# A change to a kernel

A Trainium2 kernel in raw Bass. Each change is traced through the code before it is run; then its result is given, and at the end why.

## The inputs

From the reference program:

~~~python
D_MODEL = 1024
BATCH = 1
SEQ = 512
DEPTH = 2
A_HEADS = 8
A_HEAD_DIM = 64
IDX_HEADS = 8
IDX_DIM = 64
TOPK_MAX = 256
B_HEADS = 8
Q_RANK = 256
KV_RANK = 128
NOPE_DIM = 64
ROPE_DIM = 32
V_DIM = 64
ROPE_THETA = 10000.0
NUM_BUCKETS = 32
MAX_DISTANCE = 128
D_FF = 2816
CONV_WIDTH = 3
Q_BLOCK = 128
LN_EPS = 1e-5
RMS_EPS = 1e-6
DEEPNORM_ALPHA = (2 * DEPTH) ** 0.25
DEEPNORM_BETA = (8 * DEPTH) ** -0.25
A_WIDTH = A_HEADS * A_HEAD_DIM
B_WIDTH = B_HEADS * V_DIM
SPLIT_SIZES = (A_WIDTH, A_WIDTH, A_WIDTH, IDX_HEADS * IDX_DIM, IDX_DIM, IDX_HEADS,
               Q_RANK, KV_RANK, ROPE_DIM, D_MODEL, D_MODEL)
IN_WIDTH = sum(SPLIT_SIZES)
CHUNK = 64
N_A_LAYERS = DEPTH // 2
N_B_LAYERS = DEPTH - N_A_LAYERS
RET_HEADS = 8
RET_QK_DIM = D_MODEL // RET_HEADS
RET_V_DIM = 2 * RET_QK_DIM
RET_QK_WIDTH = RET_HEADS * RET_QK_DIM
RET_WIDTH = RET_HEADS * RET_V_DIM
RET_IN_WIDTH = 2 * RET_QK_WIDTH + 2 * RET_WIDTH
DIFF_HEADS = 8
DIFF_V_DIM = 2 * DIFF_HEAD_DIM
EPS = 1e-6
def setup_inputs(seed=0):
    out = dict(first_inputs(seed))
    for name, value in second_inputs(seed + 1).items():
        if name != "x":
            out[name + "_2"] = value
    return out
def setup_inputs(seed=0):
    import zlib
    import numpy as np
    out = dict(_drawn_inputs(seed))
    spreads = {}
    factors = {'rel_bias': 8.0,
     'b_ada': 4.835,
     'q_norm_g': 8.0,
     'kv_norm_g': 8.0,
     'conv_b': 8.0,
     'kv_norm_2': 3.154,
     'lam_q2_2': 25.488,
     'lam_k2_2': 200.0,
     'sub_norm_b_2': 119.314,
     'lam_k1_2': 4.104}
    for name, (base, spread) in spreads.items():
        noise = np.random.default_rng([zlib.crc32(name.encode()), seed]).standard_normal(out[name].shape)
        drawn = base * np.exp(spread * noise) if base else spread * noise
        out[name] = jnp.asarray(drawn.astype(out[name].dtype))
    for name, factor in factors.items():
        out[name] = (out[name] * factor).astype(out[name].dtype)
    return out
~~~

## The kernel

This version passes the check below. Parts that the changes do not touch are left out, as marked.

~~~python
import math
from contextlib import ExitStack
import numpy as np
import concourse.bass as bass
from concourse import mybir
fp32 = mybir.dt.float32
fp32r = mybir.dt.float32r
bf16 = mybir.dt.bfloat16
i32 = mybir.dt.int32
ALU = mybir.AluOpType
ACT = mybir.ActivationFunctionType
P = 128
D = 1024
S = 512
DEPTH = 2
KD = D // P
NB = S // P
H = 8
HD = 64
# ... lines 20 to 27 left out
LAMBDA_INIT = 0.8 - 0.6 * math.exp(-0.3 * 1)
LN_EPS, RMS_EPS = 1e-5, 1e-6
SLOT = 2048
GSLOT = 11 * P
KB = 1024
# ... lines 33 to 37 left out
SLOT2_Q, SLOT2_V, SLOT2_GATE, SLOT2_OUTA, SLOT2_K2, SLOT2_V2, SLOT2_Q2, SLOT2_G2, SLOT2_OUTB, SLOTS2 = (
    0, 8, 16, 24, 32, 36, 40, 44, 48, 52)
TILE2_Q, TILE2_V, TILE2_GATE, TILE2_OUTA, TILE2_K2, TILE2_V2, TILE2_Q2, TILE2_G2, TILE2_OUTB, TILES2 = (
# ... lines 41 to 43 left out
Q_PRE, Q_POST, Q_KVN, Q_SUB, Q_LAM, NP2 = 0, 16, 32, 40, 41, 41 + 256
C_ID, C_ONE, C_MEAN, C_TRI, C_INV, C_SGN, C_LNE, C_RMSE, C_SEL, C_HALF, C_HOT, C_THR, NC = (
# ... lines 46 to 69 left out
    for at, half in ((D_RC, 64), (D_DC, 32)):
# ... lines 71 to 74 left out
    for at, half in ((D_SW1, 64), (D_SW2, 32)):
# ... lines 76 to 83 left out
def build(nc, a):
    ctx = ExitStack()
    with ctx:
        base = -(-nc.sbuf_base // 64) * 64
        def sb(name, shape, at, dt=fp32):
            return nc.alloc_sbuf_tensor_at(name, shape, dt, offset=base + int(at))
        def sem(name):
            return ctx.enter_context(nc.semaphore(name))
        x = sb("x", [P, KD, S], 0)
        w_raw = [sb(f"w_raw{i}", [P, SLOT], (16 + 8 * i) * KB) for i in range(2)]
        w_hi = [sb(f"w_hi{i}", [P, SLOT], (32 + 8 * i) * KB, fp32r) for i in range(2)]
        w_lo = [sb(f"w_lo{i}", [P, SLOT], (48 + 8 * i) * KB, fp32r) for i in range(2)]
        h_hi = sb("h_hi", [P, KD, S], 64 * KB, fp32r)
        h_lo = sb("h_lo", [P, KD, S], 80 * KB, fp32r)
        at = 96 * KB
        fixed = {}
        def keep(name, cols, dt=fp32):
            nonlocal at
            fixed[name] = sb(name, [P, cols], at, dt)
            at += -(-cols * 4 // 32) * 32
            return fixed[name]
        ck = keep("ck", C_SEL)
        rope = keep("rope", 2 * S)
# ... lines 107 to 109 left out
        par2 = keep("par2", NP2)
        mod = [keep(f"mod{i}", 48) for i in range(DEPTH)]
        csilu = keep("csilu", 8)
        iw_tok = keep("iw_tok", 32)
        nmax = keep("nmax", 64)
        esum = keep("esum", 64)
        rsum = keep("rsum", 64)
        top8 = keep("top8", 8)
        small = keep("small", 32)
# ... lines 119 to 124 stand in the diff
        ln_eps, rms_eps = ck[:, C_LNE:C_LNE + 1], ck[:, C_RMSE:C_RMSE + 1]
        gates = sb("gates", [P, KD, S], 109 * KB)
        gates_b = sb("gates_b", [P, KD, S], 141 * KB)
# ... lines 128 to 158 left out
        ht = [sb(f"ht{i}", [P, S], (187 + 2 * i) * KB) for i in range(2)]
        sq = [sb(f"sq{i}", [P, S], (191 + 2 * i) * KB) for i in range(2)]
        rstd = sb("rstd", [P, S], 195 * KB)
# ... lines 162 to 172 left out
        wb = [sb(f"wb{i}", [P, 2, 32], 157 * KB + 128 * i, bf16) for i in range(3)]
# ... lines 174 to 200 left out
        y2 = sb("y2", [P, KD, S], 141 * KB)
        rt2 = [sb(f"rt2{i}", [P, S], (201 + 2 * i) * KB) for i in range(2)]
        sqp = [sb(f"sqp{i}", [P, S], (64 + 2 * i) * KB) for i in range(2)]
        rstdp = sb("rstdp", [P, S], 68 * KB)
# ... lines 205 to 218 stand in the diff
        pos_loaded = sem("pos_loaded")
        w_full = [sem(f"w_full{i}") for i in range(2)]
        w_hi_done = sem("w_hi_done")
        w_ready = sem("w_ready")
        tile_done = sem("tile_done")
        tile_evac = sem("tile_evac")
# ... lines 225 to 247 left out
        h_ready = sem("h_ready")
# ... lines 249 to 265 left out
        logit = sem("logit")
# ... lines 267 to 270 left out
        o_evac = sem("o_evac")
        yt_done = sem("yt_done")
# ... lines 273 to 285 left out
        sq_ready = sem("sq_ready")
        sq_used = sem("sq_used")
# ... lines 288 to 300 left out
        x_ready = sem("x_ready")
# ... lines 302 to 318 left out
        r_var = sem("r_var")
        r_std = sem("r_std")
# ... lines 321 to 323 left out
        ry_mul = sem("ry_mul")
        ry_hi = sem("ry_hi")
        ry_lo = sem("ry_lo")
        lam_ready = sem("lam_ready")
        lam_exp = sem("lam_exp")
        wd_ready = sem("wd_ready")
# ... lines 330 to 335 stand in the diff
        def tdone(l, t):
            return TILE_PRE + l * TILES + t + 1
        def slot_no(l, m):
            return l * SLOTS + m
        def hidx(l, which):
            return 2 * l + which
        units = [(i, h) for i in range(NB) for h in range(H)]
        NU = len(units)
# ... lines 344 to 365 left out
        BIAS_BANKS = (2, 3, 6, 7)
# ... lines 367 to 369 left out
        def _(sp):
            sp.dma_start(posi[:, :], a["pos"]).then_inc(pos_loaded, 16)
            sp.dma_start(qposi[:, :], a["qpos"]).then_inc(pos_loaded, 16)
            sp.dma_start(selc[:, :], a["consts"][:, C_SEL:NC]).then_inc(loaded, 16)
# ... lines 374 to 467 left out
            sp.wait_ge(std_done, 2 * DEPTH)
            sp.dma_start(rope[:, :], tab[:, D_RC:D_DC]).then_inc(tab_loaded, 16)
            sp.dma_start(mean_w, tab[:, D_SW1:D_SW2]).then_inc(tab_loaded, 16)
            sp.wait_ge(x_ready, KD * 2 * DEPTH)
            for h in range(2):
                sp.dma_start(decay_first[h][:, :], tab[:, D_DEC + h * S:D_DEC + (h + 1) * S]).then_inc(dec0_loaded, 16)
            weights_loop(2, 2, SLOT2_OUTA, ws, 2)
            sp.wait_ge(tile_done, tdone(2, TILE2_OUTA - 1))
            sp.dma_start(decay[:, :, :], tab[:, D_DEC + 2 * S:ND].rearrange("p (h s) -> p h s", h=H - 2)
                         ).then_inc(dec_loaded, 16)
            sp.wait_ge(qk_ready, 2 + 16)
            sp.dma_start(rope[:, :], tab[:, D_DC:D_SW1]).then_inc(tab_loaded, 16)
# ... lines 480 to 489 stand in the diff
                for at in range(0, cols, 512):
                    part = slice(at, min(at + 512, cols))
                    ins = nc.gpsimd.tensor_tensor(w_lo[r][:, part], w_raw[r][:, part], w_hi[r][:, part].bitcast(fp32),
                                                  ALU.subtract)
                ins.then_inc(w_ready, 1)
            def lo(n, cols=SLOT):
                pool.wait_ge(w_hi_done, n + 1)
                lo_parts(n % 2, cols)
            def lo_loop(first, count, cols):
                with pool.Fori(0, count // 2) as it:
                    for s in range(2):
                        pool.wait_ge(w_hi_done, it * 2 + (first + s + 1))
                        lo_parts((first + s) % 2, cols)
            def norm_sub(l, which):
# ... lines 504 to 506 left out
                for f in range(3, KD):
                    if f == KD - 1:
                        pool.wait_ge(sq_used, KD * (k + 1))
                    nc.gpsimd.tensor_tensor(x[:, f, :], x[:, f, :], ht[0][:, :], ALU.subtract).then_inc(zs_ready, 1)
# ... lines 511 to 516 left out
            for l in range(DEPTH):
# ... lines 518 to 521 left out
                pool.wait_ge(w_ready, n + SLOT_UKV + 1)
# ... lines 523 to 530 left out
                lo(n + SLOT_UP + 1)
                lo_loop(n + SLOT_UP + 2, SLOT_DOWN - SLOT_UP - 2, SLOT)
                lo_loop(n + SLOT_DOWN, SLOTS - SLOT_DOWN, GSLOT)
                lo(n + SLOTS)
                norm_sub(l, 1)
                lo(n + SLOTS + 1)
            lo_loop(slot_no(2, 2), SLOT2_OUTA, SLOT)
            for U in range(NB * H):
                h, i = divmod(U, NB)
# ... lines 540 to 553 stand in the diff
                pe.wait_ge(w_ready, slot_no(l, m) + 1)
            def wait_bank(l, t, nbanks=4):
                pe.wait_ge(tile_evac, tdone(l, t - nbanks))
            def mm3(out, w, cols, xh, xl, first, last):
                nc.tensor.matmul(out, w[0][:, cols], xh, start=first, stop=False)
                nc.tensor.matmul(out, w[0][:, cols], xl, start=False, stop=False)
                return nc.tensor.matmul(out, w[1][:, cols], xh, start=False, stop=last)
            def split(l, m):
                r = slot_no(l, m) % 2
                return w_hi[r], w_lo[r]
            def tile(out, w, at, xh, xl, ks, k0=0, first=True, last=True):
                for k in range(ks):
                    ins = mm3(out, w, slice(at + k * P, at + (k + 1) * P), xh[:, k0 + k, :], xl[:, k0 + k, :],
                              first and k == 0, last and k == ks - 1)
                return ins
            def tiles_loop(l, m, t, slots, after_slot=None):
                n = slot_no(l, m)
                with pe.Fori(0, slots // 2) as it:
                    for s in range(2):
                        pe.wait_ge(w_ready, it * 2 + (n + s + 1))
                        for q in range(2):
                            tt = t + 2 * s + q
                            pe.wait_ge(tile_evac, it * 4 + tdone(l, tt - 4))
                            tile(banks[tt % 4][:, :], split(l, m + s), q * D, h_hi, h_lo, KD).then_inc(tile_done, 1)
# ... lines 578 to 584 left out
            def ada_group(first, halves, late, bank):
                pe.wait_ge(ada_used, 2 * (first + halves))
                part = first % 12 - 4 if first % 12 else 0
# ... lines 588 to 595 left out
            def bias_unit(i, G):
                n = (i + 1) * P
                bank = banks[BIAS_BANKS[G % 4]]
# ... lines 599 to 607 left out
            def ada_slot(k):
                half, s = divmod(k, 2)
# ... lines 610 to 702 left out
            def stat(w, bank, src, f, first=0):
                return nc.tensor.matmul(banks[bank][:, :], w, src, start=(f == first), stop=(f == KD - 1))
# ... lines 705 to 716 left out
            def norm_stats(l, which, f):
# ... lines 718 to 722 left out
                elif f == 7:
# ... lines 724 to 729 left out
                    for b in range(NB):
                        ins = nc.tensor.matmul(banks[6][:, b * P:(b + 1) * P], ln_tok[:, 8 + b:9 + b].broadcast_to([P, P]),
                                               ident, start=True, stop=True)
# ... lines 733 to 951 left out
            def squares(e):
                for f in range(KD):
                    pe.wait_ge(sq_ready, KD * (2 * DEPTH + e) + f + 1)
                    stat(ones, 4, sq[f % 2][:, :], f).then_inc(sq_used, 1)
# ... lines 956 to 978 left out
            def ret_transpose(U):
                pe.wait_ge(on_ready, U + 1)
                if U >= 2:
                    pe.wait_ge(ry_mul, U - 1)
# ... lines 983 to 996 left out
            pe.wait_ge(ry_lo, NB * H)
            def out_a(f, it=0):
                pe.wait_ge(w_ready, it * 2 + (slot_no(2, SLOT2_OUTA + f) + 1))
                pe.wait_ge(tile_evac, it * 2 + tdone(2, TILE2_OUTA + f - 2))
                tile(banks[f % 2][:, :], split(2, SLOT2_OUTA + f % 2), 0, y_hi, y_lo, 16).then_inc(tile_done, 1)
            e0 = KD * (2 * DEPTH + 1)
            out_a(0)
            out_a(1)
            pe.wait_ge(sq_ready, e0 + 1)
            stat(ones, 4, sqp[0][:, :], 0).then_inc(sq_used, 1)
            with pe.Fori(0, 3) as it:
                for q in range(2):
                    out_a(2 + q, it)
                    pe.wait_ge(sq_ready, it * 2 + (e0 + 2 + q))
                    nc.tensor.matmul(banks[4][:, :], ones, sqp[(1 + q) % 2][:, :], start=False, stop=False
# ... lines 1012 to 1018 stand in the diff
            def gate_step(tt, k):
                m, t = SLOT2_G2 + tt // 2, TILE2_G2 + tt
# ... lines 1021 to 1023 left out
                ins = mm3(banks[2 + tt % 2][:, :], split(2, m), slice((tt % 2) * D + k * P, (tt % 2) * D + (k + 1) * P),
                          h_hi[:, k, :], h_lo[:, k, :], k == 0, k == KD - 1)
                if k == KD - 1:
                    ins.then_inc(tile_done, 1)
            for k in range(KD):
# ... lines 1029 to 1035 stand in the diff
                    for c in range(2):
                        if t:
                            pe.wait_ge(logit, UB + 2 * (t - 1) + c + 1)
                        rows = slice(c * HD, (c + 1) * HD)
                        nc.tensor.matmul(banks[4 + c][:, 0:n], q2[rows, h, i * P:(i + 1) * P], k2[rows, h, 0:n],
                                         start=True, stop=True).then_inc(s_done, 1)
                if 2 <= t <= NU + 1:
# ... lines 1043 to 1045 left out
                    if u >= 2:
                        pe.wait_ge(pt_evac, UB + u - 1)
# ... lines 1048 to 1051 left out
                if 3 <= t <= NU + 2:
                    u = t - 3
                    i, h = units[u]
                    pe.wait_ge(pt_evac, UB + u + 1)
                    if u >= 2:
                        pe.wait_ge(o_evac, UB + u - 1)
                    for b in range(i + 1):
                        ins = nc.tensor.matmul(banks[u % 2][:, 0:P], PT2[u % 2][:, b * P:(b + 1) * P],
                                               v2[:, b, h * P:(h + 1) * P], start=(b == 0), stop=(b == i))
                    ins.then_inc(pv_done, 1)
# ... lines 1062 to 1095 stand in the diff
            act.sem_inc(tile_evac, TILE_PRE)
            n_act = 0
            def chain(ins):
                nonlocal n_act
                n_act += 1
                ins.then_inc(act_c, 1)
                act.wait_ge(act_c, n_act)
            def split_hi(l, m, cols=SLOT):
                n = slot_no(l, m)
                act.wait_ge(w_full[n % 2], 16 * (n // 2 + 1))
                A_(w_hi[n % 2][:, 0:cols], w_raw[n % 2][:, 0:cols], ACT.Copy).then_inc(w_hi_done, 1)
            def split_hi_loop(it, l, m):
                n = slot_no(l, m)
                act.wait_ge(w_full[n % 2], it * 16 + 16 * (n // 2 + 1))
                A_(w_hi[n % 2][:, :], w_raw[n % 2][:, :], ACT.Copy).then_inc(w_hi_done, 1)
# ... lines 1111 to 1133 left out
            for i, G in BIAS_UNITS:
# ... lines 1135 to 1137 left out
                if G in (10, 18, 23, 28):
                    half = (10, 18, 23, 28).index(G)
# ... lines 1140 to 1148 left out
            def evac(l, t, out, nb=4, **how):
                act.wait_ge(tile_done, tdone(l, t))
                return A_(out, banks[t % nb][:, :], how.pop("func", ACT.Copy), **how)
# ... lines 1152 to 1155 left out
            def softmax(l, kind):
# ... lines 1157 to 1159 left out
                for t in range(NU + 8):
                    tt = ended(kind, t - 1)
                    if tt is not None:
                        act.wait_ge(tile_done, tdone(l, BESIDE_TILE[kind] + tt))
                        if kind:
                            out, scale = (qa[:, tt, :], HD ** -0.5) if tt < 4 else (ka[:, tt - 4, :], 1.0)
# ... lines 1166 to 1168 left out
                    if t < NU:
# ... lines 1170 to 1172 left out
                        A_(L[t % 3][:, 0:n], L[t % 3][:, 0:n], ACT.Exp, bias=nmax[:, t:t + 1], scale=-1.0,
                           accum_out=esum[:, t:t + 1]).then_inc(exp_done, 1)
# ... lines 1175 to 1201 left out
            def norm_tail(l, which, split_after):
# ... lines 1203 to 1214 left out
                else:
                    for f in range(KD):
                        act.wait_ge(zn_ready, k * KD + f + 1)
                        A_(x[:, f, :], x[:, f, :], ACT.Identity, bias=par[l][:, P_LN2B + f:P_LN2B + f + 1],
                           scale=par[l][:, P_LN2G + f:P_LN2G + f + 1]).then_inc(x_ready, 1)
# ... lines 1220 to 1224 left out
            def rms_square(e, f, src, dst):
                if e in (0, 2):
                    act.wait_ge(x_ready, KD * (2 * DEPTH - 1 + e // 2) + f + 1)
                act.wait_ge(sq_used, KD * (2 * DEPTH + e) + f - 1)
                A_(dst[f % 2][:, :], src[:, f, :], ACT.Square).then_inc(sq_ready, 1)
# ... lines 1230 to 1357 left out
            def rms_squares(e, src, dst, out):
                for f in range(KD):
                    rms_square(e, f, src, dst)
                rms_root(e, out)
            def rms_root(e, out):
                act.wait_ge(sq_used, KD * (2 * DEPTH + e + 1))
                A_(out[:, :], banks[4][:, :], ACT.Sqrt, bias=rms_eps, scale=1.0 / D).then_inc(std_done, 1)
# ... lines 1365 to 1376 left out
            def values_loop(m, t, groups, dst, half):
                with act.Fori(0, groups) as it:
                    act.wait_ge(half_done, it + (DEPTH * HALVES + half + 1))
                    split_hi_loop(it, 2, m + 2)
                    for b in range(NB):
                        act.wait_ge(tile_done, it * 4 + tdone(2, t + b))
                        A_(dst[:, b, bass.ds(it * 512, 512)], banks[b][:, :], ACT.Copy).then_inc(tile_evac, 1)
# ... lines 1384 to 1398 left out
            def ret_hi(U):
                h, i = divmod(U, NB)
                act.wait_ge(ry_mul, U + 1)
                A_(y_hi[:, 2 * h:2 * h + 2, i * P:(i + 1) * P], yt[U % 2][:, :, :], ACT.Copy).then_inc(ry_hi, 1)
            for U in range(NB * H):
                p = U % 2
                act.wait_ge(r_var, U + 1)
                A_(bst[:, 32 + p:33 + p], bst[:, 16 + 2 * p + 1:18 + 2 * p], ACT.Sqrt, bias=rms_eps).then_inc(r_std, 1)
# ... lines 1407 to 1416 left out
            k0 = KD * (2 * DEPTH + 1)
            for f in range(KD):
                evac(2, TILE2_OUTA + f, y2[:, f, :], 2).then_inc(tile_evac, 1)
                split_hi(2, SLOT2_OUTA + f + 2)
                act.wait_ge(tile_evac, tdone(2, TILE2_OUTA + f))
# ... lines 1422 to 1428 stand in the diff
                act.wait_ge(half_done, DEPTH * HALVES + 4 + g + 1)
                split_hi(2, SLOT2_V2 + 2 * g + 2)
                if g == 1:
                    take_h(2, range(4))
                for b in range(NB):
                    evac(2, TILE2_V2 + 4 * g + b, v2[:, b, g * 512:(g + 1) * 512]).then_inc(tile_evac, 1)
                split_hi(2, SLOT2_V2 + 2 * g + 3)
            take_h(2, range(4, KD))
            raw_loop(SLOT2_Q2, TILE2_Q2, 4, q2)
# ... lines 1438 to 1444 stand in the diff
                    A_(g2[:, tt, :], banks[2 + tt % 2][:, :], ACT.Copy).then_inc(tile_evac, 1)
                    if tt % 2:
                        split_hi(2, SLOT2_G2 + tt // 2 + 2)
                    if tt == KD - 1:
                        act.wait_ge(tile_evac, tdone(2, TILE2_OUTB - 1))
                        A_(g2[:, :, :], g2[:, :, :], ACT.Silu).then_inc(g2_ready, 1)
                if t < NU:
                    n = (units[t][0] + 1) * P
                    for c in range(2):
                        act.wait_ge(logit, UB + 2 * t + c + 1)
                        e = EX[2 * (t % 2) + c]
                        A_(e[:, 0:n], e[:, 0:n], ACT.Exp, bias=nmax[:, 2 * t + c:2 * t + c + 1], scale=-1.0,
                           accum_out=esum[:, 2 * t + c:2 * t + c + 1]).then_inc(exp_done, 1)
                if 2 <= t <= NU + 1:
                    u = t - 2
                    n = (units[u][0] + 1) * P
                    act.wait_ge(t_done, UB + u + 1)
                    if u >= 2:
                        act.wait_ge(pv_done, UB + u - 1)
                    A_(PT2[u % 2][:, 0:n], banks[6 + u % 2][:, 0:n], ACT.Copy).then_inc(pt_evac, 1)
                if 4 <= t <= NU + 3:
                    u = t - 4
# ... lines 1467 to 1495 stand in the diff
            dve.sem_inc(u_ready, 1)
            dve.sem_inc(qk_ready, 2)
            n_dve = 0
            def chain(ins):
                nonlocal n_dve
                n_dve += 1
                ins.then_inc(dve_c, 1)
                dve.wait_ge(dve_c, n_dve)
# ... lines 1504 to 1510 left out
            V.tensor_scalar(qhalf[:, :], qpos[:, :], 0.5, None, ALU.add).then_inc(q_ready, 1)
# ... lines 1512 to 1646 left out
            def outputs(l, i):
                dve.wait_ge(yt_hi, aidx(l, 1) * NB + i + 1)
                at = (slice(None), slice(0, 4), slice(i * P, (i + 1) * P))
# ... lines 1650 to 1710 left out
            def affine(l, which):
                k = 2 * l + which
                g, b = (P_LN1G, P_LN1B) if which == 0 else (P_LN2G, P_LN2B)
                m, at = (mod[l], 24) if which == 0 else (mod[l + 1], 0)
# ... lines 1715 to 1922 left out
            def post_norm(e, std, tmp, gain):
                dve.wait_ge(std_done, 2 * DEPTH + e + 1)
                chain(V.reciprocal(std[:, :], std[:, :]))
                for f in range(KD):
                    chain(V.scalar_tensor_tensor(tmp[f % 2][:, :], y2[:, f, :], par2[:, gain + f:gain + f + 1], std[:, :],
                                                 ALU.mult, ALU.mult))
                    V.tensor_tensor(x[:, f, :], x[:, f, :], tmp[f % 2][:, :], ALU.add).then_inc(x_ready, 1)
# ... lines 1930 to 1946 left out
            def ret_gate(U):
                h, i = divmod(U, NB)
                at = (slice(None), slice(2 * h, 2 * h + 2), slice(i * P, (i + 1) * P))
                dve.wait_ge(rt_done, U + 1)
                if U >= 2:
                    dve.wait_ge(ry_lo, U - 1)
                V.tensor_tensor(yt[U % 2][:, :, :], banks[2 + U % 2][:, 0:256].rearrange("p (j q) -> p j q", j=2), gr[at],
                                ALU.mult).then_inc(ry_mul, 1)
            ret_weights(0)
            for U in range(NB * H):
# ... lines 1957 to 1961 left out
                V.bn_aggr(bst[:, 16 + 2 * p:18 + 2 * p], bst[:, 8 * p:8 * p + 6]).then_inc(r_var, 1)
                if U >= 3:
                    ret_gate(U - 3)
                dve.wait_ge(r_std, U + 1)
                chain(V.reciprocal(bst[:, 34 + p:35 + p], bst[:, 32 + p:33 + p]))
# ... lines 1967 to 1969 left out
                                       ALU.mult, ALU.mult).then_inc(r_inv, 1)
                if i == 1 and h + 1 < H:
                    ret_weights(h + 1)
# ... lines 1973 to 1978 stand in the diff
            rotate_loop(8, k2, TILE2_K2, 16)
            rms_h(2, Q_PRE + 8, None)
            rotate_loop(8, q2, TILE2_Q2, 24)
            for c in range(2):
                lq = par2[:, Q_LAM + 128 * c:Q_LAM + 128 * c + 64]
                lk = par2[:, Q_LAM + 128 * c + 64:Q_LAM + 128 * c + 128]
# ... lines 1985 to 1995 stand in the diff
                        dve.wait_ge(s_done, UB + 2 * t + c + 1)
                        if t >= 2:
                            dve.wait_ge(wd_ready, t - 1)
                        V.tensor_tensor_reduce(out=EX[2 * (t % 2) + c][:, 0:n], in0=banks[4 + c][:, 0:n],
                                               in1=causal[:, 512 - n:512], scale=-(HD ** -0.5), scalar=3.0e38, op0=ALU.add,
                                               op1=ALU.min, accum_out=nmax[:, 2 * t + c:2 * t + c + 1]).then_inc(logit, 1)
                if 1 <= t <= NU:
# ... lines 2003 to 2005 left out
                    dve.wait_ge(exp_done, UB + 2 * u + 2)
                    chain(V.reciprocal(ratio, esum[:, 2 * u + 1:2 * u + 2]))
                    chain(V.scalar_tensor_tensor(ratio, esum[:, 2 * u:2 * u + 1], small[:, 4:5], ratio, ALU.mult, ALU.mult))
                    if u >= 2:
                        dve.wait_ge(t_done, UB + u - 1)
                    V.scalar_tensor_tensor(PD[u % 2][:, 0:n], EX[2 * (u % 2) + 1][:, 0:n], ratio,
                                           EX[2 * (u % 2)][:, 0:n], ALU.mult, ALU.add).then_inc(wd_ready, 1)
                if 3 <= t <= NU + 2:
                    u = t - 3
                    i, h = units[u]
                    dve.wait_ge(pv_done, UB + u + 1)
# ... lines 2017 to 2051 stand in the diff
    import concourse.bacc as bacc
    from concourse.bass_utils import run_bass_kernel_spmd as run
    f = np.float32
    def cols(v, n):
        return np.asarray(v).reshape(n, P).T
    def tiles(w):
        k, m = w.shape
        return np.asarray(w).reshape(k // P, P, m // P, P).transpose(2, 1, 0, 3).reshape(m // P, P, k)
    def slots(t):
        n, _, k = t.shape
        return t.reshape(n // 2, 2, P, k).transpose(0, 2, 1, 3).reshape(n // 2, P, 2 * k)
    def moving(w):
        m = w.shape[1] // 512
        return np.asarray(w).reshape(2, 4, P, m, 512).transpose(3, 0, 2, 1, 4).reshape(2 * m, P, SLOT)
    stream, par, down, ukv, ada = [], [], [], [], []
    swap = np.arange(32) ^ 16
    for l in range(DEPTH):
        w = np.asarray(w_in[l])
        at = np.cumsum([0, 512, 512, 512, 512, 64, 8, 256, 128, 32, 1024, 1024])
# ... lines 2071 to 2083 left out
        ada.append(np.asarray(w_ada[l]).reshape(2, 4, P, 12, 512).transpose(3, 0, 2, 1, 4).reshape(24, P, SLOT))
# ... lines 2085 to 2088 left out
    wa = np.asarray(w_in_a_2[0])
    qk = wa[:, 0:2048].reshape(D, 2, H, P).transpose(0, 2, 1, 3).reshape(D, 2048)
    oa = tiles(w_out_a_2[0])
# ... lines 2092 to 2098 stand in the diff
        cols(sub_norm_b_2[0], 1), np.broadcast_to(lam, (P, 256))], axis=1)
    rel = np.asarray(rel_bias)
    before = np.concatenate([np.zeros((1, H), f), rel[:-1]])
    consts, consts2 = tables()
    pos = np.asarray(positions)[0]
# ... lines 2104 to 2110 stand in the diff
        "qpos": np.repeat(pos.reshape(P, 4).T, NBUCKET, axis=0),
        "par": np.stack(par), "par2": par2,
        "w_ada": np.concatenate(ada), "w_stream": np.stack(stream), "w_ukv": np.stack(ukv), "w_down": np.stack(down),
        "w_stream2": stream2,
    }
# ... lines 2116 to 2122 stand in the diff
~~~

## The check

Each version is built for the chip and then run in the instruction-level simulator with its race detector on. The run must end, and the outputs must be finite and agree with the reference within bounds. A version can fail by a data race, a semaphore race, a deadlock, NaN or inf, wrong values, a read of memory that it has not written, or a refusal by the build. The simulator fills memory that was never written with NaN and refuses most reads of bytes that still belong to an earlier tile.

## Change 1, to the kernel above

~~~diff
--- before.py
+++ after.py
@@ -119,6 +119,7 @@
         ln_gb = keep("ln_gb", 16)
         ln_ab = keep("ln_ab", 16)
         ln_tok = keep("ln_tok", 16)
+        fac = keep("fac", 64)
         assert at <= 109 * KB, at
         ident, ones, mean_w = ck[:, C_ID:C_ID + P], ck[:, C_ONE:C_ONE + P], ck[:, C_MEAN:C_MEAN + P]
         causal = ck[:, C_TRI:C_TRI + 512]
@@ -205,14 +206,21 @@
         tp = [sb(f"tp{i}", [P, S], (70 + 2 * i) * KB) for i in range(2)]
         k2 = sb("k2", [P, H, S], 109 * KB)
         q2 = sb("q2", [P, H, S], 125 * KB)
-        v2 = sb("v2", [P, NB, D], 157 * KB)
+        v2 = sb("v2", [P, NB, D], 141 * KB)
+        xt = sb("xt", [P, NB, D], 157 * KB)
         g2 = sb("g2", [P, H, S], 173 * KB)
         EX = [sb(f"EX{i}", [P, S], (189 + 2 * i) * KB) for i in range(4)]
         PD = [sb(f"PD{i}", [P, S], (197 + 2 * i) * KB) for i in range(2)]
-        O2 = [sb("O20", [P, D], 201 * KB), sb("O21", [P, D], 149 * KB)]
+        O2 = [sb("O20", [P, D], 201 * KB), sb("O21", [P, D], 4 * KB)]
         osq = sb("osq", [P, P], 205 * KB)
-        PT2 = [sb(f"PT2{i}", [P, S], (145 + 2 * i) * KB) for i in range(2)]
-        yd = [sb(f"yd{i}", [P, 512], (141 + 2 * i) * KB) for i in range(2)]
+        PT2 = [sb(f"PT2{i}", [P, S], 2 * i * KB) for i in range(2)]
+        yd = [sb(f"yd{i}", [P, 512], (8 + 2 * i) * KB) for i in range(2)]
+        gain_row = sb("gain_row", [P, D], 12 * KB)
+        yo_hi = sb("yo_hi", [P, KD, S], 125 * KB, fp32r)
+        yo_lo = sb("yo_lo", [P, KD, S], 173 * KB, fp32r)
+        wo = [sb(f"wo{i}", [P, SLOT], (64 + 8 * i) * KB, fp32r) for i in range(4)]
+        yg = [sb(f"yg{i}", [P, 512], (189 + 2 * i) * KB) for i in range(4)]
+        half_power, y_sq, y_var, y_inv = fac[:, 40:48], fac[:, 48:56], fac[:, 56:60], fac[:, 60:64]
         banks = [ctx.enter_context(nc.psum_tensor(f"bank{i}", [P, 512], fp32)) for i in range(8)]
         loaded = sem("loaded")
         x_loaded = sem("x_loaded")
@@ -330,6 +338,16 @@
         o_sq = sem("o_sq")
         o_norm = sem("o_norm")
         g2_ready = sem("g2_ready")
+        xt_done = sem("xt_done")
+        xt_copied = sem("xt_copied")
+        gain_loaded = sem("gain_loaded")
+        fac_ready = sem("fac_ready")
+        pool_c = sem("pool_chain")
+        y_squared = sem("y_squared")
+        yg_ready = sem("yg_ready")
+        y_summed = sem("y_summed")
+        y_scaled = sem("y_scaled")
+        y_out = sem("y_out")
         stored = sem("stored")
         bias_dram = nc.dram_tensor("bias_scratch", [S // 4, H, 4, S], fp32, kind="Internal").ap()
         TILE_PRE = 4
@@ -480,10 +498,13 @@
             sp.dma_start(mean_w, tab[:, D_SW2:D_BLK]).then_inc(tab_loaded, 16)
             sp.dma_start(causal, tab[:, D_BLK:D_DEC]).then_inc(tab_loaded, 16)
             weights_loop(2, SLOT2_OUTA + 2, SLOTS2 - SLOT2_OUTA - 2, ws, SLOT2_OUTA + 2)
-            for j in range(KD):
-                sp.wait_ge(x_ready, (2 * DEPTH + 1) * KD + j + 1)
-                sp.dma_start(a["out"][j], x[:, j, :]).then_inc(stored, 16)
-            sp.wait_ge(stored, 16 * KD)
+            sp.wait_ge(h_ready, KD * (hidx(2, 2) + 1))
+            sp.dma_start(gain_row[:, :], a["gain"]).then_inc(gain_loaded, 16)
+            for g in range(2 * NB):
+                at = slice(512 * (g % 2), 512 * (g % 2) + 512)
+                sp.wait_ge(y_out, g + 1)
+                sp.dma_start(a["out"][g // 2][:, at], xt[:, g // 2, at]).then_inc(stored, 16)
+            sp.wait_ge(stored, 16 * 2 * NB)
         @block.gpsimd
         def _(pool):
             def lo_parts(r, cols):
@@ -540,14 +561,50 @@
                 at = (slice(None), slice(2 * h, 2 * h + 2), slice(i * P, (i + 1) * P))
                 pool.wait_ge(ry_hi, U + 1)
                 nc.gpsimd.tensor_tensor(y_lo[at], yt[U % 2][:, :, :], y_hi[at].bitcast(fp32), ALU.subtract).then_inc(ry_lo, 1)
-            lo_loop(slot_no(2, SLOT2_OUTA + 2), SLOT2_OUTB - SLOT2_OUTA, SLOT)
-            for i in range(NB):
+            lo_loop(slot_no(2, SLOT2_OUTA + 2), SLOT2_OUTB - SLOT2_OUTA - 2, SLOT)
+            n_pool = 0
+            def chain(ins):
+                nonlocal n_pool
+                n_pool += 1
+                ins.then_inc(pool_c, 1)
+                pool.wait_ge(pool_c, n_pool)
+            def head_factors(i):
+                e0 = esum[:, 16 * i:16 * i + 16].rearrange("p (h c) -> p h c", c=2)[:, :, 0]
+                pool.wait_ge(o_sq, H * (i + 1))
+                chain(nc.gpsimd.tensor_tensor(fac[:, 32:40], e0, e0, ALU.mult))
+                chain(nc.gpsimd.tensor_tensor(fac[:, 32:40], small[:, 8 + 8 * (i % 2):16 + 8 * (i % 2)], fac[:, 32:40], ALU.add))
+                chain(nc.gpsimd.tensor_tensor(fac[:, 8 * i:8 * i + 8], fac[:, 32:40], half_power, ALU.pow))
+                pool.sem_inc(fac_ready, 1)
+            def out_lo(i):
                 for c in range(2):
                     at = (slice(None), slice(4 * c, 4 * c + 4), slice(i * P, (i + 1) * P))
                     pool.wait_ge(ry_hi, NB * H + 2 * i + c + 1)
-                    nc.gpsimd.tensor_tensor(h_lo[at], yd[c][:, :].rearrange("p (j q) -> p j q", j=4),
-                                            h_hi[at].bitcast(fp32), ALU.subtract).then_inc(ry_lo, 1)
-            lo_loop(slot_no(2, SLOT2_OUTB + 2), SLOTS2 - SLOT2_OUTB - 2, SLOT)
+                    nc.gpsimd.tensor_tensor(yo_lo[at], yd[c][:, :].rearrange("p (j q) -> p j q", j=4),
+                                            yo_hi[at].bitcast(fp32), ALU.subtract).then_inc(ry_lo, 1)
+            def out_weights(s):
+                n = slot_no(2, SLOT2_OUTB + s)
+                pool.wait_ge(w_hi_done, n + 1)
+                for at in range(0, SLOT, 512):
+                    part = slice(at, at + 512)
+                    ins = nc.gpsimd.tensor_tensor(wo[2 * s - 3][:, part], w_raw[n % 2][:, part],
+                                                  wo[2 * s - 4][:, part].bitcast(fp32), ALU.subtract)
+                ins.then_inc(w_ready, 1)
+            lo(slot_no(2, SLOT2_OUTB))
+            pool.wait_ge(lam_ready, 1)
+            head_factors(0)
+            lo(slot_no(2, SLOT2_OUTB + 1))
+            out_lo(0)
+            out_weights(2)
+            head_factors(1)
+            out_weights(3)
+            out_lo(1)
+            head_factors(2)
+            out_lo(2)
+            head_factors(3)
+            out_lo(3)
+            for i in range(NB):
+                pool.wait_ge(y_summed, i + 1)
+                nc.gpsimd.tensor_tensor(y_inv[:, i:i + 1], y_var[:, i:i + 1], half_power[:, 0:1], ALU.pow).then_inc(y_scaled, 1)
         @block.tensor
         def _(pe):
             def wait_slot(l, m):
@@ -1012,7 +1069,15 @@
                                      ).then_inc(sq_used, 1)
             pe.wait_ge(sq_ready, e0 + KD)
             stat(ones, 4, sqp[1][:, :], KD - 1).then_inc(sq_used, 1)
-            squares(2)
+            for f in range(KD):
+                pe.wait_ge(sq_ready, KD * (2 * DEPTH + 2) + f + 1)
+                stat(ones, 4, sq[f % 2][:, :], f).then_inc(sq_used, 1)
+                pe.wait_ge(x_ready, KD * 2 * DEPTH + f + 1)
+                if f >= 3:
+                    pe.wait_ge(xt_copied, f - 2)
+                for b in range(NB):
+                    ins = nc.tensor.transpose(banks[5 + f % 3][:, b * P:(b + 1) * P], x[:, f, b * P:(b + 1) * P], ident)
+                ins.then_inc(xt_done, 1)
             swap_loop(2, SLOT2_K2, TILE2_K2, 4, k2, 16, mean_w, 1, 5)
             values_loop(SLOT2_V2, TILE2_V2, 2)
             swap_loop(2, SLOT2_Q2, TILE2_Q2, 4, q2, 24, mean_w, 2, 5)
@@ -1029,7 +1094,40 @@
                 gate_step(0, k)
             pe.wait_ge(qk_ready, 2 + 32)
             UB = 2 * DEPTH * NU
-            for t in range(NU + 10):
+            OUT_BANK = (3, 4, 5, 6, 0, 1, 3, 4)
+            def out_step(g, k):
+                i, s = g // 2, 2 * (g % 2) + k // 4
+                tokens = slice(i * P, (i + 1) * P)
+                if k % 4 == 0:
+                    wait_slot(2, SLOT2_OUTB + s)
+                    pe.wait_ge(ry_lo, NB * H + 2 * i + k // 4 + 1)
+                if k == 0 and g in (1, 2):
+                    pe.wait_ge(logit, UB + 2 * NU)
+                if k == 0 and g in (4, 5):
+                    pe.wait_ge(o_evac, UB + NU - 5 + g)
+                if k == 0 and g >= 6:
+                    pe.wait_ge(y_squared, g - 5)
+                    pe.wait_ge(yg_ready, g - 5)
+                w = split(2, SLOT2_OUTB + s) if s < 2 else (wo[2 * s - 4], wo[2 * s - 3])
+                at = slice((k % 4) * 512, (k % 4) * 512 + 512)
+                ins = mm3(banks[OUT_BANK[g]][:, :], (yo_hi[:, k, tokens], yo_lo[:, k, tokens]), slice(0, P),
+                          w[0][:, at], w[1][:, at], k == 0, k == KD - 1)
+                if k == KD - 1:
+                    ins.then_inc(tile_done, 1)
+            def out_turn(i, c):
+                bank = 7 if i == NB - 1 and c else 2
+                pe.wait_ge(o_norm, i + 1)
+                if i == 0 and c == 0:
+                    pe.wait_ge(tile_evac, tdone(2, TILE2_OUTB - 1))
+                if bank == 2 and i + c:
+                    pe.wait_ge(ry_mul, NB * H + 2 * i + c)
+                for j in range(4):
+                    ins = nc.tensor.transpose(banks[bank][:, j * P:(j + 1) * P],
+                                              O2[i % 2][:, (4 * c + j) * P:(4 * c + j + 1) * P], ident)
+                ins.then_inc(yt_done, 1)
+            out_steps = [(g, k) for g in range(2 * NB) for k in range(KD)]
+            taken = 0
+            for t in range(NU + 3):
                 if t < NU:
                     i, h = units[t]
                     n = (i + 1) * P
@@ -1062,34 +1160,16 @@
                 if t < len(BESIDE[3]):
                     for tt, k in BESIDE[3][t]:
                         gate_step(tt, k)
-                if t >= 9 and (t - 9) % H == H - 1:
-                    i = (t - 9) // H
-                    pe.wait_ge(o_norm, i + 1)
-                    if i == 0:
-                        pe.wait_ge(tile_evac, tdone(2, TILE2_OUTB - 1))
-                    for c in range(2):
-                        if i:
-                            pe.wait_ge(ry_mul, NB * H + 2 * (i - 1) + c + 1)
-                        for j in range(4):
-                            ins = nc.tensor.transpose(banks[2 + c][:, j * P:(j + 1) * P],
-                                                      O2[i % 2][:, (4 * c + j) * P:(4 * c + j + 1) * P], ident)
-                        ins.then_inc(yt_done, 1)
-            e0 = KD * (2 * DEPTH + 3)
-            for f in range(KD):
-                if f % 2 == 0:
-                    wait_slot(2, SLOT2_OUTB + f // 2)
-                wait_bank(2, TILE2_OUTB + f, 2)
-                for half in range(2):
-                    if f == 0:
-                        pe.wait_ge(ry_lo, NB * H + 2 * NB - 1 + half)
-                    ins = tile(banks[f % 2][:, :], split(2, SLOT2_OUTB + f // 2), (f % 2) * D + 512 * half, h_hi, h_lo, 4,
-                               4 * half, half == 0, half == 1)
-                ins.then_inc(tile_done, 1)
-                if f:
-                    pe.wait_ge(sq_ready, e0 + f)
-                    stat(ones, 4, sq[(f - 1) % 2][:, :], f - 1).then_inc(sq_used, 1)
-            pe.wait_ge(sq_ready, e0 + KD)
-            stat(ones, 4, sq[1][:, :], KD - 1).then_inc(sq_used, 1)
+                if t >= 2 * H and t % H < 2:
+                    out_turn(t // H - 2, t % H)
+                for _ in range(1 if 20 <= t < 28 else 2 if t in (NU, NU + 1) else 0):
+                    out_step(*out_steps[taken])
+                    taken += 1
+            for g, k in out_steps[taken:]:
+                if (g, k) == (2, 4):
+                    out_turn(NB - 1, 0)
+                    out_turn(NB - 1, 1)
+                out_step(g, k)
         @block.scalar
         def _(act):
             A_ = nc.scalar.activation
@@ -1422,7 +1502,16 @@
                 act.wait_ge(sq_used, k0 + f - 1)
                 A_(sqp[f % 2][:, :], y2[:, f, :], ACT.Square).then_inc(sq_ready, 1)
             rms_root(1, rstdp)
-            rms_squares(2, x, sq, rstd)
+            def xt_copy(f):
+                act.wait_ge(xt_done, f + 1)
+                A_(xt[:, :, f * P:(f + 1) * P], banks[5 + f % 3][:, :].rearrange("p (b q) -> p b q", b=NB), ACT.Copy
+                   ).then_inc(xt_copied, 1)
+            for f in range(KD):
+                rms_square(2, f, x, sq)
+                if f:
+                    xt_copy(f - 1)
+            rms_root(2, rstd)
+            xt_copy(KD - 1)
             take_h(1)
             raw_loop(SLOT2_K2, TILE2_K2, 4, k2)
             for g in range(2):
@@ -1438,7 +1527,15 @@
             act.wait_ge(lam_ready, 1)
             A_(small[:, 2:4], small[:, 0:2], ACT.Exp).then_inc(lam_exp, 1)
             UB = 2 * DEPTH * NU
-            for t in range(NU + 11):
+            def out_square(g):
+                act.wait_ge(tile_done, tdone(2, TILE2_OUTB + g))
+                A_(rope[:, 0:S], banks[(3, 4, 5, 6, 0, 1, 3, 4)[g]][:, :], ACT.Square, scale=1.0 / 32,
+                   accum_out=y_sq[:, g:g + 1]).then_inc(y_squared, 1)
+            def out_hi(i, c):
+                act.wait_ge(ry_mul, NB * H + 2 * i + c + 1)
+                A_(yo_hi[:, 4 * c:4 * c + 4, i * P:(i + 1) * P],
+                   yd[c][:, :].rearrange("p (j q) -> p j q", j=4), ACT.Copy).then_inc(ry_hi, 1)
+            for t in range(NU + 4):
                 tt = 0 if t == 0 else ended(3, t - 1)
                 if tt is not None:
                     act.wait_ge(tile_done, tdone(2, TILE2_G2 + tt))
@@ -1467,29 +1564,25 @@
                     i, h = units[u]
                     act.wait_ge(o_evac, UB + u + 1)
                     if h == 0 and i >= 2:
-                        act.wait_ge(r_var, NB * H + i - 1)
+                        act.wait_ge(fac_ready, i - 1)
                     if u:
                         act.wait_ge(o_sq, u)
-                    A_(osq[:, :], O2[i % 2][:, h * P:(h + 1) * P], ACT.Square,
+                    A_(osq[:, :], O2[i % 2][:, h * P:(h + 1) * P], ACT.Square, scale=(P * RMS_EPS) ** -0.5,
                        accum_out=small[:, 8 + 8 * (i % 2) + h:9 + 8 * (i % 2) + h]).then_inc(o_sq, 1)
-                    if h == H - 1:
-                        act.wait_ge(r_var, NB * H + i + 1)
-                        A_(small[:, 24:32], small[:, 24:32], ACT.Sqrt, bias=rms_eps, scale=1.0 / P).then_inc(r_std, 1)
-                if t >= 10 and (t - 10) % H == H - 1:
-                    i = (t - 10) // H
-                    for c in range(2):
-                        act.wait_ge(ry_mul, NB * H + 2 * i + c + 1)
-                        A_(h_hi[:, 4 * c:4 * c + 4, i * P:(i + 1) * P],
-                           yd[c][:, :].rearrange("p (j q) -> p j q", j=4), ACT.Copy).then_inc(ry_hi, 1)
-            k0 = KD * (2 * DEPTH + 3)
-            for f in range(KD):
-                evac(2, TILE2_OUTB + f, y2[:, f, :], 2).then_inc(tile_evac, 1)
-                if f % 2 and SLOT2_OUTB + f // 2 + 2 < SLOTS2:
-                    split_hi(2, SLOT2_OUTB + f // 2 + 2)
-                act.wait_ge(tile_evac, tdone(2, TILE2_OUTB + f))
-                act.wait_ge(sq_used, k0 + f - 1)
-                A_(sq[f % 2][:, :], y2[:, f, :], ACT.Square).then_inc(sq_ready, 1)
-            rms_root(3, rstd)
+                if t >= 2 * H + 2 and (t - 2) % H < 2:
+                    out_hi((t - 2) // H - 2, (t - 2) % H)
+                if t in (18, 22):
+                    m = SLOT2_OUTB + (2 if t == 18 else 3)
+                    n = slot_no(2, m)
+                    act.wait_ge(w_full[n % 2], 16 * (n // 2 + 1))
+                    A_(wo[0 if t == 18 else 2][:, :], w_raw[n % 2][:, :], ACT.Copy).then_inc(w_hi_done, 1)
+                if t == 29:
+                    out_square(0)
+            out_square(1)
+            out_hi(NB - 1, 0)
+            out_hi(NB - 1, 1)
+            for g in range(2, 2 * NB):
+                out_square(g)
         @block.vector
         def _(dve):
             V = nc.vector
@@ -1973,6 +2066,7 @@
             ret_gate(NB * H - 3)
             ret_gate(NB * H - 2)
             ret_gate(NB * H - 1)
+            V.memset(half_power, -0.5)
             post_norm(1, rstdp, tp, Q_POST)
             rms_h(1, Q_KVN, 2)
             dve.wait_ge(tab_loaded, 16 * 5)
@@ -1985,11 +2079,27 @@
                 ins = V.tensor_tensor_reduce(out=osq[:, 64 * c:64 * c + 64], in0=lq, in1=lk, scale=1.0, scalar=0.0, op0=ALU.mult,
                                              op1=ALU.add, accum_out=small[:, c:c + 1])
             ins.then_inc(lam_ready, 1)
+            chain(V.tensor_scalar(small[:, 5:6], par2[:, Q_SUB:Q_SUB + 1], (1.0 - LAMBDA_INIT) * RMS_EPS ** -0.5, None, ALU.mult))
             dve.wait_ge(lam_exp, 1)
             chain(V.tensor_tensor(small[:, 4:5], small[:, 2:3], small[:, 3:4], ALU.subtract))
             chain(V.tensor_scalar(small[:, 4:5], small[:, 4:5], LAMBDA_INIT, -1.0, ALU.add, ALU.mult))
             UB = 2 * DEPTH * NU
-            for t in range(NU + 11):
+            def head_norm(i):
+                o = O2[i % 2][:, :].rearrange("p (h d) -> p h d", h=H)
+                dve.wait_ge(fac_ready, i + 1)
+                V.tensor_tensor(o, o, fac[:, 8 * i:8 * i + 8].rearrange("p (h o) -> p h o", o=1).broadcast_to([P, H, P]),
+                                ALU.mult).then_inc(o_norm, 1)
+            def out_gate(i, c):
+                at = (slice(None), slice(4 * c, 4 * c + 4), slice(i * P, (i + 1) * P))
+                if i == 0 and c == 0:
+                    dve.wait_ge(g2_ready, 1)
+                if i:
+                    dve.wait_ge(ry_lo, NB * H + 2 * (i - 1) + c + 1)
+                dve.wait_ge(yt_done, 2 * DEPTH * NB + 2 * i + c + 1)
+                V.scalar_tensor_tensor(yd[c][:, :].rearrange("p (j q) -> p j q", j=4),
+                                       banks[7 if i == NB - 1 and c else 2][:, :].rearrange("p (j q) -> p j q", j=4),
+                                       small[:, 5:6], g2[at], ALU.mult, ALU.mult).then_inc(ry_mul, 1)
+            for t in range(NU + 3):
                 if t < NU:
                     n = (units[t][0] + 1) * P
                     for c in range(2):
@@ -2017,35 +2127,29 @@
                     if h == 0 and i >= 2:
                         dve.wait_ge(yt_done, 2 * DEPTH * NB + 2 * (i - 1))
                     V.tensor_copy(O2[i % 2][:, h * P:(h + 1) * P], banks[u % 2][:, 0:P]).then_inc(o_evac, 1)
-                if t >= 5 and (t - 5) % H == H - 1:
-                    i = (t - 5) // H
-                    r0 = rsum[:, 16 * i:16 * i + 16].rearrange("p (h c) -> p h c", c=2)[:, :, 0]
-                    e0 = esum[:, 16 * i:16 * i + 16].rearrange("p (h c) -> p h c", c=2)[:, :, 0]
-                    ssq = small[:, 8 + 8 * (i % 2):16 + 8 * (i % 2)]
-                    ms = small[:, 24:32]
-                    chain(V.reciprocal(r0, e0))
-                    dve.wait_ge(o_sq, H * (i + 1))
-                    chain(V.tensor_tensor(ms, ssq, r0, ALU.mult))
-                    V.tensor_tensor(ms, ms, r0, ALU.mult).then_inc(r_var, 1)
-                    dve.wait_ge(r_std, NB * H + i + 1)
-                    chain(V.reciprocal(ms, ms))
-                    chain(V.scalar_tensor_tensor(ms, ms, 1.0 - LAMBDA_INIT, r0, ALU.mult, ALU.mult))
-                    o = O2[i % 2][:, :].rearrange("p (h d) -> p h d", h=H)
-                    V.tensor_tensor(o, o, ms.rearrange("p (h o) -> p h o", o=1).broadcast_to([P, H, P]), ALU.mult
-                                    ).then_inc(o_norm, 1)
-                if t >= 10 and (t - 10) % H == H - 1:
-                    i = (t - 10) // H
-                    if i == 0:
-                        dve.wait_ge(g2_ready, 1)
-                    for c in range(2):
-                        at = (slice(None), slice(4 * c, 4 * c + 4), slice(i * P, (i + 1) * P))
-                        if i:
-                            dve.wait_ge(ry_lo, NB * H + 2 * (i - 1) + c + 1)
-                        dve.wait_ge(yt_done, 2 * DEPTH * NB + 2 * i + c + 1)
-                        V.scalar_tensor_tensor(yd[c][:, :].rearrange("p (j q) -> p j q", j=4),
-                                               banks[2 + c][:, :].rearrange("p (j q) -> p j q", j=4),
-                                               par2[:, Q_SUB:Q_SUB + 1], g2[at], ALU.mult, ALU.mult).then_inc(ry_mul, 1)
-            post_norm(3, rstd, ht, Q_POST + 8)
+                if t >= 13 and (t - 13) % H == 0:
+                    head_norm((t - 13) // H)
+                if t >= 2 * H + 1 and (t - 1) % H < 2:
+                    out_gate((t - 1) // H - 2, (t - 1) % H)
+            head_norm(NB - 1)
+            out_gate(NB - 1, 0)
+            out_gate(NB - 1, 1)
+            dve.wait_ge(gain_loaded, 16)
+            for i in range(NB):
+                for c in range(2):
+                    g = 2 * i + c
+                    dve.wait_ge(tile_done, tdone(2, TILE2_OUTB + g))
+                    V.tensor_tensor(yg[g % 4][:, :], banks[(3, 4, 5, 6, 0, 1, 3, 4)[g]][:, :], gain_row[:, 512 * c:512 * c + 512],
+                                    ALU.mult).then_inc(yg_ready, 1)
+                dve.wait_ge(y_squared, 2 * i + 2)
+                V.scalar_tensor_tensor(y_var[:, i:i + 1], y_sq[:, 2 * i:2 * i + 1], RMS_EPS, y_sq[:, 2 * i + 1:2 * i + 2], ALU.add,
+                                       ALU.add).then_inc(y_summed, 1)
+                dve.wait_ge(yg_ready, 2 * i + 2)
+                dve.wait_ge(y_scaled, i + 1)
+                for c in range(2):
+                    o = xt[:, i, 512 * c:512 * c + 512]
+                    V.scalar_tensor_tensor(o, yg[(2 * i + c) % 4][:, :], y_inv[:, i:i + 1], o, ALU.mult, ALU.add
+                                           ).then_inc(y_out, 1)
 def kernel(x, c, positions, rel_bias, w_ada, b_ada, w_in, q_norm_g, w_uq, kv_norm_g, w_ukv, w_branch_a, w_branch_b,
            w_out, ln1_g, ln1_b, w_up, conv_w, conv_b, w_down, ln2_g, ln2_b, pre_norm_2, post_norm_2, w_in_a_2,
            w_out_a_2, kv_norm_2, w_kv_2, w_in_b_2, lam_q1_2, lam_k1_2, lam_q2_2, lam_k2_2, sub_norm_b_2, w_out_b_2):
@@ -2092,7 +2196,7 @@
     wk, wb = np.asarray(w_kv_2), np.asarray(w_in_b_2[0])
     stream2 = np.concatenate([
         slots(tiles(qk)), moving(wa[:, 2048:4096]), slots(tiles(wa[:, 4096:])), oa,
-        slots(tiles(wk[:, 0:1024])), moving(wk[:, 1024:]), slots(tiles(wb)), slots(tiles(w_out_b_2[0]))])
+        slots(tiles(wk[:, 0:1024])), moving(wk[:, 1024:]), slots(tiles(wb)), moving(np.asarray(w_out_b_2[0]))])
     lam = np.concatenate([lam_q1_2[0], lam_k1_2[0], lam_q2_2[0], lam_k2_2[0]])
     par2 = np.concatenate([
         *[cols(pre_norm_2[l], 8) for l in range(2)], *[cols(post_norm_2[l], 8) for l in range(2)], cols(kv_norm_2, 8),
@@ -2104,7 +2208,7 @@
     arrays = {
         "x": np.asarray(x)[0].T.reshape(KD, P, S).transpose(1, 0, 2),
         "c": cols(c[0], 8),
-        "consts": consts, "consts2": consts2,
+        "consts": consts, "consts2": consts2, "gain": np.broadcast_to(np.asarray(post_norm_2[1]), (P, D)),
         "rel": np.concatenate([np.tile(np.concatenate([rel, before], axis=1), (4, 1)),
                                np.tile(np.repeat(rel[-1], 4), 4)[:, None]], axis=1),
         "pos": np.broadcast_to(pos, (P, S)),
@@ -2116,7 +2220,7 @@
     arrays = {k: np.ascontiguousarray(v) for k, v in arrays.items()}
     nc = bacc.Bacc("TRN2", target_bir_lowering=False, num_devices=1)
     args = {k: nc.dram_tensor(k, v.shape, mybir.dt.from_np(v.dtype), kind="ExternalInput").ap() for k, v in arrays.items()}
-    args["out"] = nc.dram_tensor("out", (KD, P, S), fp32, kind="ExternalOutput").ap()
+    args["out"] = nc.dram_tensor("out", (NB, P, D), fp32, kind="ExternalOutput").ap()
     build(nc, args)
     r = run(nc, [arrays], core_ids=[0])
-    return r.results[0]["out"].reshape(D, S).T.reshape(1, S, D)
+    return r.results[0]["out"].reshape(1, S, D)
~~~

### Trace

1. Hunks in order.
- `fac` (64 columns) joins the kept region.
- `v2` moves to 141K and `xt` takes 157K. `O2[1]`, `PT2`, `yd` and `gain_row` lie over `x` (0..16K), `yo_hi` over `q2`, `yo_lo` over `g2`, `wo` over `h_hi/h_lo`, and `yg` over `EX`.
- Ten semaphores are added.
- SP loads the gain and stores eight blocks of `xt`.
- Pool computes the head factors, the low parts, two weight splits and `y_inv`.
- PE transposes `x` through banks 5..7, runs 64 `out_step`s over OUT_BANK, and turns O2 in banks 2 and 7.
- ACT does the `xt` copies, `out_square` into `rope`, and `out_hi`.
- DVE does `head_norm`, `out_gate` and the final scaling.
- The host changes the weight layout, the gain and the output shape.

2. Space. `fac` adds 256 bytes below 109K. The widths of `ck` and several others are left out, so the total cannot be formed.

3. Is `x` dead before its overlays are written? The gain DMA waits for `h_ready` 8*(6+1)=56, the end of `rms_h(2, ...)` if each call adds 8. The transposes of `x` precede the K2 tiles on PE, and DVE's `rotate_loop` for k2 needs those tiles before `rms_h(2)`. Matmuls complete in order, so PE's last `x` read precedes gain, `PT2`, `O2[1]` and `yd`.

4. `v2` over `y2`. The last `y2` reader is `post_norm(1)`, before `rms_h(1)` on DVE. V2 tiles need that h, so the evacuation comes later. `xt` is written after `xt_done`, which PE raises after every `out_a`. Other names at 157K are partly left out.

5. Transpose banks. f=0,3,6 use bank 5, f=1,4,7 bank 6, f=2,5 bank 7. f=3 waits for `xt_copied` 1, which ACT gives after its square 1; f=7 waits for 5. Square f waits for `x_ready` and for `sq_used` only up to f-1, so no cycle forms. The swap work in bank 5 needs ACT's k2 evacuations, issued after `xt_copy(7)`.

6. `yo_hi` over `q2`. Both are [P,8,512]. `out_hi(0,0)` at ACT t=18 writes heads 0..3, columns 0..127, whose scores ran at t=0..3. Block 1 is written at t=26,27 after its scores at t=8..15, and block 3 after the loop. `yo_lo` over `g2`: the block (i,c) is read by `out_gate(i,c)`, then `ry_mul`, `ry_hi`, Pool. Both are ordered.

7. Weights. `lo_loop` now ends at OUTB-1, followed by `lo` for OUTB and OUTB+1. Slots s=2,3 go to `wo[0..3]`, over h buffers whose last readers are the gate tiles. ACT waited for those tiles before t=18. `moving` gives slot 2*m+half, matching `s = 2 * (g % 2) + k // 4`. In `mm3` the stationary operand is yo [P,128 tokens] and the moving one is [P,512], so the output fits one bank.

8. Does the Pool order deadlock? `head_factors(0)` needs `o_sq` 8 (ACT t=11), `out_lo(0)` needs t=18,19, `out_weights(2)` t=18, `head_factors(1)` t=19, `out_weights(3)` t=22, `out_lo(1)` t=26,27, and `head_factors(2)` t=27. ACT's own waits are `fac_ready` 1 at t=20 and 2 at t=28. DVE needs `fac_ready` 2 at t=21 and 3 at t=29. PE t=20 needs `ry_lo` +1 and t=24 needs +2. Each is produced earlier.

9. Arithmetic. The factor is (ssq/(P·eps)+e0²)^-0.5, and `small[:, 5:6]` carries (1-λ)·eps^-0.5, equal to the removed norm. The squares have scale 1/32, so the two sums give the mean over 1024, and eps is added once. `half_power` is set before `lam_ready` on DVE, and Pool waits for that. The Trainium skill does not say whether Pool takes `pow`.

10. PE writes to output banks. g=0 uses bank 3 after `out_turn(0,0)` waited for all gate evacuations. g=1,2 wait for `logit` UB+64. Bank 6 for g=3 is free after `pt_evac` UB+31, waited at t=33. g=4,5 wait for `o_evac` UB+31 and UB+32. g=6,7 wait for `y_squared` and `yg_ready` 1 and 2. No PE write meets a reader.

11. Two readers of each output bank. ACT `out_square(g)` waits only for `tile_done` of g, then reads bank (3,4,5,6,0,1,3,4)[g]. DVE waits for the same `tile_done` and reads the same bank into `yg[g % 4]`. Does anything order the two? `y_squared` is waited by DVE only after both reads of the pair, and ACT never waits for `yg_ready`. For g=2 both are released by one increment. The Trainium skill's PSUM page counts a ScalarE read with a VectorE read of one bank and quadrant as a collision and gives wrong data, so this is an unordered bank conflict.

12. The scratch `rope[:, 0:S]` is written by all eight `out_square` calls. Is each write ordered with the one before? The old scratch `osq` is guarded by `act.wait_ge(o_sq, u)`, an ACT wait on ACT's own increments. For g=0 to g=1, the later `o_sq` waits at t=31..35 cover it. For g=1 to g=2, ACT waits for `ry_mul` twice and `tile_done` of g=2. That tile needs `o_norm` 4, `ry_mul` +6 and `ry_lo` for i=1, none of which depend on `y_squared` 2. g=2 to g=3 adds nothing. So these writes rest only on ACT's FIFO issue.

13. `yg` reuse. g=4 writes `yg[0]`, read at i=0. Between them DVE waits for `y_scaled` 2, which follows a DVE operation later than that read. Closed. `xt` stores wait for `y_out` g+1. Closed.

14. Weighing. Layout, counts, arithmetic and waits for the large overlays hold. Two places remain open, both in the output tail: ACT and DVE reading one PSUM bank with no order, and successive ACT writes of `rope` without the wait that `osq` has. Either would be reported as an access conflict, at the first output groups. The forecast is a data race. The doubt is whether the detector counts read against read, or same-queue writes.

Verdict before the run: it fails with a data race (chance of passing: 44 in 100).

### Result

The version failed with a data race.

~~~text
PsumBankConflict: PSUM bank conflict (core 0): DVE READ(bank4) and the earlier Activation READ(bank4) both use PSUM bank 4, partitions 0-31, and nothing orders them: the earlier instruction is Activation instruction #1413 and engine DVE is only synchronized with Activation instructions through #1412.
Prior Instruction I-14097 : ACT Activation wait:S[tile_done]>=350 out=[dt.float32@rope_59_set:[[1024, 128], [1, 512]], dt.float32@fac_75_set+49:[[64, 128], [1, 1]]] in=[dt.float32@bank4_set:[[512, 128], [1, 512]], 0, 0.03125, 0] func=ActivationFunctionType.Square  update:S[y_squared]++1
Current Instruction I-18864 : DVE TensorTensor wait:S[tile_done]>=350 out=[dt.float32@yg1_256_set:[[512, 128], [1, 512]]] in=[dt.float32@bank4_set:[[512, 128], [1, 512]], dt.float32@gain_row_248_set+512:[[1024, 128], [1, 512]]] op=AluOpType.mult  update:S[yg_ready]++1
~~~

## Trying a fix

Step 11 found this fault: the message's bank4 pair is `out_square(1)` and the `yg1` multiply, both released by `tile_done` 350. DVE must await ACT's read of each group, so `y_squared` moves before it. Step 12's `rope` writes gain the self-wait that `osq` has.

~~~diff
--- before.py
+++ after.py
@@ -1529,4 +1529,6 @@
             UB = 2 * DEPTH * NU
             def out_square(g):
+                if g:
+                    act.wait_ge(y_squared, g)
                 act.wait_ge(tile_done, tdone(2, TILE2_OUTB + g))
                 A_(rope[:, 0:S], banks[(3, 4, 5, 6, 0, 1, 3, 4)[g]][:, :], ACT.Square, scale=1.0 / 32,
@@ -2140,7 +2142,7 @@
                     g = 2 * i + c
                     dve.wait_ge(tile_done, tdone(2, TILE2_OUTB + g))
+                    dve.wait_ge(y_squared, g + 1)
                     V.tensor_tensor(yg[g % 4][:, :], banks[(3, 4, 5, 6, 0, 1, 3, 4)[g]][:, :], gain_row[:, 512 * c:512 * c + 512],
                                     ALU.mult).then_inc(yg_ready, 1)
-                dve.wait_ge(y_squared, 2 * i + 2)
                 V.scalar_tensor_tensor(y_var[:, i:i + 1], y_sq[:, 2 * i:2 * i + 1], RMS_EPS, y_sq[:, 2 * i + 1:2 * i + 2], ALU.add,
                                        ALU.add).then_inc(y_summed, 1)
~~~

Each DVE read of an output bank now follows ACT's read of it, and `y_squared` 2i+2 still precedes the sum of `y_sq`. ACT's last waits on DVE are for `out_gate`, ahead of DVE's tail, so no cycle forms. PE's waits for groups 6 and 7 are unchanged. Counts and space stay the same. The remaining risk is a second fault in the tail, such as a wrong value or an overlay that the first stop hid. Chance of passing: 85 in 100.

The patched version passed the check.

The pass confirms that ordering DVE's read of each output bank behind ACT's read cures the reported conflict; the patched version was not run on a chip. The argument before the run that no cycle forms left out one path: ACT's `tile_done` waits for groups 6 and 7 depend, through PE's waits for `yg_ready` 1 and 2, on DVE's reads of groups 0 and 1. Of ACT's `out_square` calls those reads need only `y_squared` 1 and 2, which ACT gives earlier, so the conclusion holds. The `tile_done` wait kept before `y_squared` is redundant. The self-wait in `out_square` was not tested alone, so nothing shows that the check needs it; at g=1 it repeats order that step 12 found.

## Why change 1 failed

The rule comes from the Trainium skill's PSUM page: two engines on one bank and quadrant need an order, read against read included.

Before the change ACT alone read the output banks, copying them into `y2`, and DVE's `post_norm` read `y2` in SBUF after `std_done`.

In the failing version one `tile_done` increment releases both reads of group 1 and nothing else orders them, so on a chip they can overlap, raise `PSUM_COLLISION` and return wrong data.

The trace in hindsight. Step 11 decided it, though it argued for every bank. Bank 3 at g=0 is already ordered: `out_square(0)` precedes the last `o_sq` increments, and `head_norm(NB - 1)` waits for `fac_ready` 4, which Pool gives after `o_sq` 32. The first exposed group is g=1.

Step 12's suspicion about successive ACT writes of `rope[:, 0:S]` is not settled. The patched version adds the wait, so whether the checker would have objected without it was not run.

The result settles the doubt in step 14 about read against read. The pass shows that build and simulator accept `ALU.pow` on Pool (step 9), which settles nothing for a chip. Step 2 could form no total; the assert on `at` held, since the version was built.

To carry over. When two engines access one PSUM bank in the same quadrant, at whatever addresses and even if both only read, check that something orders one access after the other, directly or through other waits. A shared wait for the matmul's semaphore does not.
